# A change to a kernel

A Trainium2 kernel in Tile. Each change is traced through the code before it is run; then its result is given, and at the end why.

## The inputs

From the reference program:

~~~python
D_MODEL = 1024
BATCH = 1
SEQ = 512
DEPTH = 1
M_HEADS = 4
M_DV = 128
M_DQK = 64
M_CHUNK = 64
M_CONV = 4
A_HEADS = 8
A_DH = 64
IDX_HEADS = 8
IDX_DIM = 64
TOPK_MAX = 256
Q_BLOCK = 128
REL_BUCKETS = 32
REL_MAX_DIST = 128
D_FF = 2816
FFN_CONV = 3
EPS = 1e-6
M_WIDTH = M_HEADS * M_DV
A_WIDTH = A_HEADS * A_DH
D_MIX = M_WIDTH + A_WIDTH
IN_SIZES = (M_HEADS * M_DQK, M_HEADS * M_DQK, M_WIDTH, M_WIDTH, M_HEADS, M_HEADS,
            A_WIDTH, A_WIDTH, A_WIDTH, IDX_HEADS * IDX_DIM, IDX_DIM, IDX_HEADS)
D_IN = 2 * M_HEADS * M_DQK + 2 * M_WIDTH + 2 * M_HEADS + 3 * A_WIDTH + IDX_HEADS * IDX_DIM + IDX_DIM + IDX_HEADS
_first_inputs = first_inputs
_narrow_inputs = first_inputs
CHUNK = 64
SUB_CHUNK = 16
HG_DK = 128
HG_HEADS = D_MODEL // HG_DK
HG_DV = D_MODEL // HG_HEADS
HG_FD = HG_HEADS * HG_DK
HG_DI = HG_HEADS * HG_DV
LB_TAIL_LOGIT = 2.0
GM_BLOCK = 128
GM_WIDTH = D_MODEL
GM_GROUPS = 8
GM_CG = GM_WIDTH // GM_GROUPS
LN_EPS = 1e-5
RMS_EPS = 1e-6
def setup_inputs(seed=0):
    out = dict(first_inputs(seed))
    for name, value in second_inputs(seed + 1).items():
        if name != "x":
            out[name + "_2"] = value
    for name, value in third_inputs(seed + 2).items():
        if name != "x":
            out[name + "_3"] = value
    return out
def setup_inputs(seed=0):
    import zlib
    import numpy as np
    out = dict(_drawn_inputs(seed))
    spreads = {}
    factors = {'pool_scale_3': 3.314}
    for name, (base, spread) in spreads.items():
        noise = np.random.default_rng([zlib.crc32(name.encode()), seed]).standard_normal(out[name].shape)
        drawn = base * np.exp(spread * noise) if base else spread * noise
        out[name] = __import__('jax').numpy.asarray(drawn.astype(out[name].dtype))
    for name, factor in factors.items():
        out[name] = (out[name] * factor).astype(out[name].dtype)
    return out
~~~

## The kernel

This version passes the check below. Parts that the changes do not touch are left out, as marked.

~~~python
import math
from contextlib import ExitStack
import numpy as np
import concourse.bass as bass
import concourse.tile as tile
from concourse import mybir
from concourse._compat import with_exitstack
from concourse.masks import make_identity
F32 = mybir.dt.float32
F32R = mybir.dt.float32r
I32 = mybir.dt.int32
U32 = mybir.dt.uint32
# ... lines 13 to 15 left out
P = 128
S = 512
D = 1024
NT = S // P
KT = D // P
# ... lines 21 to 23 left out
N_EXP = 32
class Env:
    def __init__(self, ctx, tc):
        self.tc, self.nc = tc, tc.nc
        nc = self.nc
        self.cst = ctx.enter_context(tc.tile_pool(name="cst", bufs=1))
        self.wl = ctx.enter_context(tc.tile_pool(name="wl", bufs=3))
        self.wh = ctx.enter_context(tc.tile_pool(name="wh", bufs=2))
        self.wo = ctx.enter_context(tc.tile_pool(name="wo", bufs=2))
        self.psp = ctx.enter_context(tc.tile_pool(name="ps", bufs=8, space=bass.MemoryType.PSUM))
        self.dram = ctx.enter_context(tc.tile_pool(name="dr", bufs=1, space=bass.MemoryType.DRAM))
        self.ident = self.cst.tile([P, P], F32, name="ident")
        make_identity(nc, self.ident)
# ... lines 37 to 42 stand in the diff
    def ps(self, s="ps"):
# ... lines 44 to 54 stand in the diff
    def wblock(self, w, k0, nk, c0, n):
        src = w[k0 * P:(k0 + nk) * P, c0:c0 + n].rearrange("(k p) n -> p k n", p=P)
        return self.weights(lambda land: [(land[:, :nk, :n], src)], nk, n)
    def split(self, hi, lo, src, scale=None):
        nc = self.nc
        if scale is None:
            nc.scalar.activation(hi, src, AF.Copy)
            nc.vector.tensor_tensor(lo, src, hi.bitcast(F32), op=ALU.subtract)
        else:
            nc.scalar.activation(hi, src, AF.Copy, scale=scale)
            nc.vector.scalar_tensor_tensor(lo, src, scale, hi.bitcast(F32), op0=ALU.mult, op1=ALU.subtract)
    def slot(self, nm, dt=F32):
        return self.act.tile([P, 4, 512], dt, tag="b8", name=self.name(nm))
    def acts(self, k):
        out = []
        for _ in range((k + 3) // 4):
            hi = self.slot("ah", F32R)
            lo = self.slot("al", F32R)
            out.append((hi, lo))
        return out
    def mm3(self, out, st, mv, first, last):
        mm = self.nc.tensor.matmul
        mm(out, st[0], mv[0], start=first, stop=False)
        mm(out, st[1], mv[0], start=False, stop=False)
        mm(out, st[0], mv[1], start=False, stop=last)
    def gemm_tok(self, xs, K, w, c0, cn, consume):
        for cc in range(c0, c0 + cn, 512):
            n = min(512, c0 + cn - cc)
            acc = None
            for k0 in range(0, K, 4):
                nk = min(4, K - k0)
                hi, lo = self.wblock(w, k0, nk, cc, n)
                if acc is None:
                    acc = [self.ps("pa") for _ in range(NT)]
                xh, xl = xs[k0 // 4]
                for t in range(NT):
                    for k in range(nk):
                        ts = slice(t * P, (t + 1) * P)
                        self.mm3(acc[t][:, :n], (xh[:, k, ts], xl[:, k, ts]), (hi[:, k, :n], lo[:, k, :n]),
                                 k0 + k == 0, k0 + k == K - 1)
                    if k0 + nk == K:
                        consume(t, cc, n, acc[t])
    def gemm_feat(self, xs, K, w, c0, cn, consume):
        for cc in range(c0, c0 + cn, 512):
            n = min(512, c0 + cn - cc)
            self.feat_block(xs, K, lambda k0, nk: self.wblock(w, k0, nk, cc, n), n, cc, consume)
    def feat_block(self, xs, K, load, n, cc, consume):
        fts = [(f, min(P, n - f)) for f in range(0, n, P)]
        acc = None
        for k0 in range(0, K, 4):
            nk = min(4, K - k0)
            hi, lo = load(k0, nk)
            if acc is None:
                acc = [self.ps("pf") for _ in fts]
            xh, xl = xs[k0 // 4]
            for (f, m), a in zip(fts, acc):
                for k in range(nk):
                    self.mm3(a[:m, :], (hi[:, k, f:f + m], lo[:, k, f:f + m]), (xh[:, k, :], xl[:, k, :]),
# ... lines 113 to 115 left out
    def bcast(self, pool, src, n, tag):
        t = pool.tile([P, n], F32, tag=tag, name=self.name(tag))
        self.nc.sync.dma_start(t, src.rearrange("(o n) -> o n", o=1).broadcast_to([P, n]))
        return t
    def transpose_in(self, xs, t, src, k=KT):
        for g in range(0, k, 4):
            pt = self.ps("pt").rearrange("p (a b) -> p a b", a=4)
            for j in range(4):
                self.nc.tensor.transpose(pt[:, j, :], src[:, (g + j) * P:(g + j + 1) * P], self.ident)
            hi, lo = xs[g // 4]
            ts = slice(t * P, (t + 1) * P)
            self.split(hi[:, :, ts], lo[:, :, ts], pt)
    def rstd(self, pool, ssq, n, eps, tag):
# ... lines 129 to 133 left out
        nc.gpsimd.tensor_tensor(r, v, self.half[:shape[0], :].to_broadcast(shape), op=ALU.pow)
# ... lines 135 to 141 left out
    def layer_norm(self, pool, x, eps, out):
        nc = self.nc
        st = pool.tile([P, 2, 6], F32, tag="bn", name=self.name("bn"))
        for i in range(2):
            nc.vector.bn_stats(st[:, i, :], x[:, i * 512:(i + 1) * 512])
        mv = pool.tile([P, 2], F32, tag="mv", name=self.name("mv"))
        nc.vector.bn_aggr(mv, st)
        r = self.rstd(pool, mv[:, 1:2], 1, eps, "rs")
        nc.vector.tensor_scalar(out, x, mv[:, 0:1], r, op0=ALU.subtract, op1=ALU.mult)
M_H, M_DQK, M_DV, M_L = 4, 64, 128, 64
A_H = 8
def block1(e, a, res):
# ... lines 154 to 156 left out
    blk = ExitStack()
    e.act = blk.enter_context(tc.tile_pool(name="act", bufs=4))
    h = e.acts(KT)
    with ExitStack() as ph:
        tmp = ph.enter_context(tc.tile_pool(name="tmp1", bufs=2))
        sm = ph.enter_context(tc.tile_pool(name="sm1", bufs=2))
        gain = e.bcast(tmp, a["norm_mix"][0], D, "gain")
        for t in range(NT):
            xt = tmp.tile([P, D], F32, tag="xt", name=e.name("xt"))
# ... lines 166 to 169 left out
    with ExitStack() as ph:
        fm = ph.enter_context(tc.tile_pool(name="fm", bufs=12))
        mix = ph.enter_context(tc.tile_pool(name="mix", bufs=1))
        sm = ph.enter_context(tc.tile_pool(name="sm", bufs=2))
# ... lines 174 to 226 left out
        nc.scalar.activation(kx, pk2, AF.Copy, scale=kn)
# ... lines 228 to 237 left out
        back = t2("back")[:, :P]
# ... lines 239 to 242 left out
        for hh in range(0, A_H, 2):
# ... lines 244 to 294 left out
        nc.scalar.activation(ab, ab, AF.Exp, scale=-1.0)
# ... lines 296 to 312 left out
        nc.scalar.activation(emt, emt, AF.Exp, scale=-1.0)
# ... lines 314 to 372 left out
        for qt in range(NT):
# ... lines 374 to 378 left out
            for hh in range(A_H):
# ... lines 380 to 390 left out
                nm = sm.tile([P, 1], F32, tag="nm", name=e.name("nm"))
# ... lines 392 to 396 left out
                pt = t2("pt")
# ... lines 398 to 438 left out
        for t in range(NT):
            states(t)
            ts = slice(t * P, (t + 1) * P)
# ... lines 442 to 455 left out
            dn = sm.tile([P, 4], F32, tag="dn", name=e.name("dn"))
            pn = [e.ps("pn"), e.ps("pn")]
            for hh in range(4):
                p0 = 64 * (hh % 2)
                o = pn[hh % 2][:, (hh // 2) * 130:(hh // 2) * 130 + 130]
                nc.tensor.matmul(o, ex[:, hh, :], vx[:, t, hh, :], start=True, stop=False, skip_group_check=True)
                for i in range(2):
                    c = 2 * t + i
                    if c:
                        nc.tensor.matmul(o[i * 64:(i + 1) * 64, :],
                                         qs[hh // 2][p0:p0 + 64, t * P + i * 64:t * P + i * 64 + 64],
                                         st[hh // 2, c - 1][p0:p0 + 64, :], start=False, stop=True, skip_group_check=True)
            ab4 = sm.tile([P, 4], F32, tag="ab4", name=e.name("ab4"))
# ... lines 469 to 473 left out
            ss = sm.tile([P, 4], F32, tag="ss4", name=e.name("ss4"))
            for hh in range(4):
                o = pn[hh % 2][:, (hh // 2) * 130:(hh // 2) * 130 + 128]
                nc.scalar.activation(hm[:, hh * P:(hh + 1) * P], o, AF.Square, scale=dn[:, hh:hh + 1],
                                     accum_out=ss[:, hh:hh + 1])
            r4 = e.rstd(sm, ss, 128, 1e-6, "r4")
            nc.vector.tensor_tensor(r4, r4, dn, op=ALU.mult)
            for hh in range(4):
                o = pn[hh % 2][:, (hh // 2) * 130:(hh // 2) * 130 + 128]
                nc.vector.scalar_tensor_tensor(hm[:, hh * P:(hh + 1) * P], o, r4[:, hh:hh + 1],
                                               go[:, t, hh * P:(hh + 1) * P], op0=ALU.mult, op1=ALU.mult)
# ... lines 485 to 490 left out
        e.gemm_tok(cat, KT, a["w_out"][0], 0, D, add_x)
    with ExitStack() as ph:
        hid = ph.enter_context(tc.tile_pool(name="hid", bufs=1))
        tmp = ph.enter_context(tc.tile_pool(name="tmp2", bufs=2))
        sm = ph.enter_context(tc.tile_pool(name="sm2", bufs=2))
        NF = D_FF // P
        gain = e.bcast(tmp, a["norm_ffn"][0], D, "gain")
        h = e.acts(KT)
        for t in range(NT):
            y = tmp.tile([P, D], F32, tag="y", name=e.name("y"))
            e.rms(sm, x[:, t, :], gain, 1e-6, y)
# ... lines 502 to 504 left out
        rows = tmp.tile([2 * NF, 4, P], F32, name="rows")
        nc.sync.dma_start(rows[:, 0:3, :], a["ffn_conv_w"][0].rearrange("j (f p) -> f j p", p=P))
        nc.sync.dma_start(rows[:, 3, :], a["ffn_conv_b"][0].rearrange("(f p) -> f p", p=P))
        pc = e.ps("pc")
        for j in range(4):
            nc.tensor.transpose(pc[:, j * 44:(j + 1) * 44], rows[:, j, :], e.ident[:44, :44])
# ... lines 511 to 513 left out
        def conv(f, pz):
            y = tmp.tile([P, S], F32, tag="cy", name=e.name("cy"), bufs=4)
            nc.scalar.activation(y, pz, AF.Identity, bias=fb[:, f:f + 1], scale=fw[:, f, 2:3])
# ... lines 517 to 536 left out
        gain = e.bcast(tmp, a["norm_final"], D, "gain")
        def done(t):
            y = tmp.tile([P, D], F32, tag="y", name=e.name("y"))
            e.rms(sm, x[:, t, :], gain, 1e-6, y)
            nc.vector.tensor_copy(x[:, t, :], y)
        def add(t, cs, pz):
            nc.vector.tensor_tensor(x[:, t, cs], x[:, t, cs], pz, op=ALU.add)
        down(e, hd, NF, a["w_down"][0], add, done)
    blk.close()
    return x
class Ada:
    def __init__(self, e, a):
        nc = e.nc
        self.e, self.a = e, a
        self.cond = e.cst.tile([P, KT], F32, name="cond")
        nc.sync.dma_start(self.cond, a["c_2"][0].rearrange("(k p) -> p k", p=P))
        nc.scalar.activation(self.cond, self.cond, AF.Silu)
        self.one = e.cst.tile([P, 1], F32, name="one")
        nc.vector.memset(self.one, 1.0)
        e.mod = e.dram.tile([1, 6 * D], F32, name="mod")
    def step(self, pool, i):
        e, nc, a = self.e, self.e.nc, self.a
# ... lines 559 to 565 stand in the diff
                if k0 + k == 0:
                    nc.vector.tensor_scalar(acc, land[:, k, :], s, None, op0=ALU.mult)
                else:
                    nc.vector.scalar_tensor_tensor(acc, land[:, k, :], s, acc, op0=ALU.mult, op1=ALU.add)
        pm = e.ps("pada")
        nc.tensor.matmul(pm[:1, :], self.one, acc, start=True, stop=True)
        row = pool.tile([1, 512], F32, tag="row", name=e.name("row"))
        nc.sync.dma_start(row, a["b_ada_2"][:, cs])
# ... lines 574 to 576 left out
        nc.sync.dma_start(e.mod[:, cs], row)
def down(e, hd, NF, w, add, done):
    acc = [[e.ps("pdn") for _ in range(2)] for _ in range(NT)]
    for k0 in range(0, NF, 4):
        nk = min(4, NF - k0)
        (hh, hl), = e.acts(4)
        e.split(hh[:, :nk, :], hl[:, :nk, :], hd[:, k0:k0 + nk, :])
        blocks = [e.wblock(w, k0, nk, c, 512) for c in (0, 512)]
        last = k0 + nk == NF
        for t in range(NT):
            for c in range(2):
                for k in range(nk):
                    ts = slice(t * P, (t + 1) * P)
                    e.mm3(acc[t][c], (hh[:, k, ts], hl[:, k, ts]), (blocks[c][0][:, k, :], blocks[c][1][:, k, :]),
                          k0 + k == 0, k0 + k == NF - 1)
                if last:
                    add(t, slice(c * 512, c * 512 + 512), acc[t][c])
            if last:
                done(t)
HG = 8
ALPHA = float(2.0 ** 0.25)
def block2(e, a, x, res):
# ... lines 599 to 602 left out
    blk = ExitStack()
    e.act = blk.enter_context(tc.tile_pool(name="b8", bufs=12))
    def modulated(x, shift, scale, keep):
        h = e.acts(KT)
        with ExitStack() as ph:
            tmp = ph.enter_context(tc.tile_pool(name=e.name("tmp"), bufs=2))
            sm = ph.enter_context(tc.tile_pool(name=e.name("sm"), bufs=2))
            sh = e.bcast(tmp, e.mod[0, shift * D:(shift + 1) * D], D, "sh")
            sc = e.bcast(tmp, e.mod[0, scale * D:(scale + 1) * D], D, "sc")
            for t in range(NT):
# ... lines 613 to 615 left out
                e.layer_norm(sm, x[:, t, :], 1e-5, y)
# ... lines 617 to 622 left out
    with ExitStack() as ph:
        hp = ph.enter_context(tc.tile_pool(name="hp", bufs=1))
        t2p = ph.enter_context(tc.tile_pool(name="ht2", bufs=6))
        sm = ph.enter_context(tc.tile_pool(name="hsm", bufs=2))
        def t2(nm):
            return t2p.tile([P, S], F32, tag="t2", name=e.name(nm))
# ... lines 629 to 632 left out
        nc.vector.tensor_tensor(lg, lg, mx[:, None, :].to_broadcast([P, 2, HG]), op=ALU.subtract)
# ... lines 634 to 640 left out
        nw = e.bcast(hp, a["hgrn_norm_w_2"][0], P, "nw")
# ... lines 642 to 650 left out
        for i in range(2):
            z = hp.tile([P, NT, P], F32, name=f"sct{i}")
            nc.gpsimd.memset(z, 0.0)
            sct.append(z)
# ... lines 655 to 657 left out
        for i in range(2):
            z = hp.tile([P, 8, 5], F32, name=f"rf{i}")
            nc.gpsimd.memset(z, 0.0)
            rf.append(z)
        ya = e.acts(KT)
        go2 = res.tile([P, 2, NT, 512], F32, tag="res", name="go2")
        for g in range(2):
# ... lines 665 to 690 left out
            for j in range(4):
# ... lines 692 to 731 left out
                for t in range(NT):
                    ts = slice(t * P, (t + 1) * P)
# ... lines 734 to 745 left out
                        s1 = sm.tile([P, P], F32, tag="hs", name=e.name("hs"), bufs=6)
# ... lines 747 to 757 left out
                for t in range(NT):
                    ts = slice(t * P, (t + 1) * P)
# ... lines 760 to 765 left out
    with ExitStack() as ph:
        gp = ph.enter_context(tc.tile_pool(name="gp", bufs=1))
        tmp = ph.enter_context(tc.tile_pool(name="gt", bufs=2))
        sm = ph.enter_context(tc.tile_pool(name="gsm", bufs=2))
# ... lines 770 to 794 left out
        for t in range(NT):
# ... lines 796 to 798 left out
            for i in range(2):
                w = vv[i][:, t, :]
                cs = slice(i * 512, i * 512 + 512)
# ... lines 802 to 849 left out
    with ExitStack() as ph:
        hidp = ph.enter_context(tc.tile_pool(name="hid2", bufs=1))
        tmp = ph.enter_context(tc.tile_pool(name="ft", bufs=2))
        NF = D_FF // P
# ... lines 854 to 863 left out
        g2 = e.bcast(tmp, e.mod[0, 5 * D:6 * D], D, "gb")
        deepnorm(e, tc, x, a["ln2_w_2"][0], a["ln2_b_2"][0], lambda add, done: down(e, hd, NF, a["w_ffn_out_2"][0], add, done), g2)
    blk.close()
    return x
def out_proj(e, xs, w, add, done):
    def f(t, c, n, pz):
        add(t, slice(c, c + n), pz)
        if c + n == D:
            done(t)
    e.gemm_tok(xs, KT, w, 0, D, f)
def deepnorm(e, tc, x, w, b, product, gain):
    nc = e.nc
    with ExitStack() as ph:
        tmp = ph.enter_context(tc.tile_pool(name=e.name("dn"), bufs=1))
        sm = ph.enter_context(tc.tile_pool(name=e.name("dns"), bufs=2))
        wb = e.bcast(tmp, w, D, "dnw")
        bb = e.bcast(tmp, b, D, "dnb")
        def add(t, cs, pz):
            xt = x[:, t, cs]
            if gain is None:
                nc.vector.scalar_tensor_tensor(xt, xt, ALPHA, pz, op0=ALU.mult, op1=ALU.add)
            else:
                y = sm.tile([P, 512], F32, tag="dy", name=e.name("dy"))
                nc.vector.tensor_tensor(y, gain[:, cs], pz, op=ALU.mult)
                nc.vector.scalar_tensor_tensor(xt, xt, ALPHA, y, op0=ALU.mult, op1=ALU.add)
        def done(t):
            xt = x[:, t, :]
            e.layer_norm(sm, xt, 1e-5, xt)
            nc.vector.tensor_tensor(xt, xt, wb, op=ALU.mult)
            nc.vector.tensor_tensor(xt, xt, bb, op=ALU.add)
        product(add, done)
N_EXP, TOPK = 32, 4
LIM, SW = 7.0, 1.702
def block3(e, a, x, res, out):
    nc, tc = e.nc, e.tc
    blk = ExitStack()
    e.act = blk.enter_context(tc.tile_pool(name="b8c", bufs=8))
    with ExitStack() as ph:
        pp = ph.enter_context(tc.tile_pool(name="p3", bufs=1))
        tmp = ph.enter_context(tc.tile_pool(name="t3", bufs=3))
        xt = e.acts(KT)
        for t in range(NT):
            e.transpose_in(xt, t, x[:, t, :])
        cols = pp.tile([P, 4, 4], F32, name="cols")
        rows = pp.tile([16, P], F32, name="rows")
        nc.sync.dma_start(rows[0:12, :], a["conv_w_3"][0].rearrange("j (f p) -> (j f) p", p=P))
        nc.sync.dma_start(rows[12:16, :], a["pool_scale_3"][0].rearrange("(f p) -> f p", p=P))
        pc = e.ps("pc")
        nc.tensor.transpose(pc[:, :16], rows, e.ident[:16, :16])
# ... lines 913 to 921 left out
        cat = e.acts(KT)
        w_in = a["w_in_3"][0]
        bg, cg = e.slot("bg"), e.slot("cg")
        def keep(dst, c0):
            def f(c, m, pz):
                nc.scalar.activation(dst[:, (c - c0) // P, :], pz, AF.Copy)
            return f
        e.gemm_feat(xt, KT, w_in, 1024, 512, keep(cg, 1024))
        e.gemm_feat(xt, KT, w_in, 512, 512, keep(bg, 512))
# ... lines 931 to 940 left out
        e.gemm_feat(xt, KT, w_in, 1536, 512, got_v)
        def got_pool(c, m, pz):
# ... lines 943 to 945 left out
            nc.scalar.activation(v, pz, AF.Copy)
# ... lines 947 to 954 left out
            nc.vector.scalar_tensor_tensor(s, s, 1.0 / w, v, op0=ALU.mult, op1=ALU.subtract)
            py = e.ps("py")
            nc.tensor.matmul(py, pm[:, g, :], s, start=True, stop=True)
            e.split(cat[0][0][:, g, :], cat[0][1][:, g, :], py, cols[:, 3, g:g + 1])
        e.gemm_feat(xt, KT, w_in, 0, 512, got_pool)
        deepnorm(e, tc, x, a["ln1_g_3"][0], a["ln1_b_3"][0],
                 lambda add, done: out_proj(e, cat, a["w_out_3"][0], add, done), None)
    blk.close()
# ... lines 963 to 973 stand in the diff
        tc = e.tc
        self.ctx = ExitStack()
        self.xd = e.dram.tile([S, D], F32, name="x3d")
        self.yd = e.dram.tile([N_EXP * P, D], F32, name="yd")
        self.posd = e.dram.tile([N_EXP, P, NT], F32, name="posd")
        self.ged = e.dram.tile([N_EXP, P, NT], F32, name="ged")
    def close(self):
        self.ctx.close()
    def route(self):
        e, nc, a, x, cp = self.e, self.e.nc, self.a, self.x, self.cp
        ph = ExitStack()
        tmp = ph.enter_context(e.tc.tile_pool(name="rt", bufs=2))
        E = N_EXP
# ... lines 987 to 989 left out
        rb = e.bcast(tmp, a["router_b_3"][0], E, "rb")
        upper = cp.tile([P, P], F32, name="upper")
        ones = cp.tile([P, P], F32, name="ones")
# ... lines 993 to 998 left out
        self.slot1 = cp.tile([P, P], F32, name="slot1")
        nc.gpsimd.iota(self.slot1, pattern=[[1, P]], base=1, channel_multiplier=0, allow_small_or_imprecise_dtypes=True)
        self.tok = cp.tile([P, NT], F32, name="tok")
        nc.gpsimd.iota(self.tok, pattern=[[P, NT]], base=0, channel_multiplier=1, allow_small_or_imprecise_dtypes=True)
        self.gates = cp.tile([P, NT, TOPK], F32, name="gates")
        self.pos1 = cp.tile([P, E, NT], F32, name="pos1")
        self.row = cp.tile([P, NT, TOPK], I32, name="row")
        self.gT = cp.tile([E, S], F32, name="gT")
        mask = cp.tile([P, NT, E], F32, name="mask")
        for t in range(NT):
            nc.sync.dma_start(xdv[:, t, :], x[:, t, :])
            xt = tmp.tile([P, KT, P], F32, tag="xt", name=e.name("xt"))
            for g in range(2):
                pt = e.ps("pt").rearrange("p (a b) -> p a b", a=4)
                for j in range(4):
                    nc.tensor.transpose(pt[:, j, :], x[:, t, (4 * g + j) * P:(4 * g + j + 1) * P], e.ident)
                nc.scalar.activation(xt[:, 4 * g:4 * g + 4, :], pt, AF.Copy)
            pl = e.ps("pl")
            for k in range(KT):
                nc.tensor.matmul(pl[:, :E], xt[:, k, :], rw[:, k, :], start=k == 0, stop=k == KT - 1)
# ... lines 1019 to 1026 left out
            hot = tmp.tile([P, TOPK, E], F32, tag="hot", name=e.name("hot"), bufs=4)
            nc.vector.tensor_tensor(hot, ie[:, None, :].to_broadcast([P, TOPK, E]),
                                    fi[:, :, None].to_broadcast([P, TOPK, E]), op=ALU.is_equal)
            nc.vector.tensor_reduce(mask[:, t, :], hot.rearrange("p k e -> p e k"), axis=AX.X, op=ALU.add)
# ... lines 1031 to 1034 left out
            nc.vector.scalar_tensor_tensor(self.pos1[:, :, t], pp[:, :E], 1.0, mask[:, t, :], op0=ALU.add, op1=ALU.mult)
            nm = tmp.tile([P, 1], F32, tag="nm", name=e.name("nm"))
            nc.vector.tensor_scalar(nm, m8[:, 0:1], -1.0, None, op0=ALU.mult)
            sx = tmp.tile([P, 1], F32, tag="sx", name=e.name("sx"))
            gt = tmp.tile([P, TOPK], F32, tag="gt", name=e.name("gt"))
            nc.scalar.activation(gt, m8[:, :TOPK], AF.Exp, bias=nm, accum_out=sx)
# ... lines 1041 to 1043 left out
            nc.vector.tensor_tensor(hr, hot, self.pos1[:, None, :, t].to_broadcast([P, TOPK, E]), op=ALU.mult)
# ... lines 1045 to 1050 left out
            nc.gpsimd.tensor_tensor(hr, hot, gt[:, :, None].to_broadcast([P, TOPK, E]), op=ALU.mult)
# ... lines 1052 to 1054 left out
            nc.sync.dma_start(self.posd[:, :, t].rearrange("e p -> p e"), self.pos1[:, :, t])
            pg = e.ps("pg")
            nc.tensor.transpose(pg[:E, :P], ge, e.ident)
            nc.vector.tensor_copy(self.gT[:, t * P:(t + 1) * P], pg[:E, :P])
        pn = e.ps("pn")
        for t in range(NT):
            nc.tensor.matmul(pn[:, :E], ones, mask[:, t, :], start=t == 0, stop=t == NT - 1)
        most = tmp.tile([1, 1], F32, tag="most", name="most")
        nc.vector.tensor_reduce(most, pn[0:1, :E], axis=AX.X, op=ALU.max)
        self.count = cp.tile([1, E + 1], I32, name="count")
        nc.vector.tensor_copy(self.count[:, :E], pn[0:1, :E])
        nc.vector.tensor_copy(self.count[:, E:], most)
# ... lines 1067 to 1072 stand in the diff
            for c in range(2):
                pb = e.ps("pb")
                nc.tensor.matmul(pb, self.gT[:, t * P:(t + 1) * P], bd[:, c * 512:(c + 1) * 512], start=True, stop=True)
                xs = x[:, t, c * 512:(c + 1) * 512]
                nc.vector.scalar_tensor_tensor(xs, xs, ALPHA, pb, op0=ALU.mult, op1=ALU.add)
# ... lines 1078 to 1084 stand in the diff
        for t in range(NT):
            nc.tensor.matmul(pi[:, :1], hot[:, t, :], self.tok[:, t:t + 1], start=t == 0, stop=t == NT - 1)
        idx = self.wp.tile([P, 1], I32, tag="idx", name=e.name("idx"))
        nc.vector.tensor_copy(idx, pi[:, :1])
        xg = self.wp.tile([P, D], F32, tag="xg", name=e.name("xg"))
        nc.gpsimd.indirect_dma_start(out=xg, out_offset=None, in_=self.xd,
                                     in_offset=bass.IndirectOffsetOnAxis(ap=idx[:, :1], axis=0))
        return xg, hot
    def turn(self, src, nm, scale=None):
        e, nc = self.e, self.e.nc
        pt = e.ps("pt").rearrange("p (a b) -> p a b", a=4)
        for j in range(4):
            nc.tensor.transpose(pt[:, j, :], src[:, j * P:(j + 1) * P], e.ident)
        hi = self.wp.tile([P, 4, P], F32R, tag=nm + "h", name=e.name(nm), bufs=4)
        lo = self.wp.tile([P, 4, P], F32R, tag=nm + "l", name=e.name(nm), bufs=4)
        e.split(hi, lo, pt, scale)
        return hi, lo
    def glu(self, pg, pu):
        e, nc = self.e, self.e.nc
        g = self.wp.tile([P, 512], F32, tag="g", name=e.name("g"))
        nc.vector.tensor_scalar(g, pg, LIM, None, op0=ALU.min)
        nc.scalar.activation(g, g, AF.Silu, scale=SW)
        u = self.wp.tile([P, 512], F32, tag="u", name=e.name("u"))
        nc.vector.tensor_scalar(u, pu, LIM, -LIM, op0=ALU.min, op1=ALU.max)
# ... lines 1109 to 1159 stand in the diff
    def crowded(self):
        e, nc, tc, a, x = self.e, self.e.nc, self.e.tc, self.a, self.x
        most = nc.values_load(self.count[0:1, N_EXP:], min_val=0, max_val=S)
        with tc.If(most > P):
            with tc.For_i(0, N_EXP, 1) as i, ExitStack() as ph:
                pool = ph.enter_context(tc.tile_pool(name="cr", bufs=1))
                cnt = pool.tile([1, 1], I32, name="cnt")
                nc.sync.dma_start(cnt, self.cd[:, bass.ds(i, 1)])
# ... lines 1168 to 1171 left out
    def rest(self, i, r):
        e, nc, tc, a, x = self.e, self.e.nc, self.e.tc, self.a, self.x
        one = bass.ds(i, 1)
        with ExitStack() as ph:
            self.wp = ph.enter_context(tc.tile_pool(name=f"cw{r}", bufs=2))
            pos = self.wp.tile([P, NT], F32, tag="pos", name=e.name("pos"))
            nc.sync.dma_start(pos, self.posd[one].rearrange("o p t -> p (o t)"))
            gate = self.wp.tile([P, NT], F32, tag="gate", name=e.name("gate"))
            nc.sync.dma_start(gate, self.ged[one].rearrange("o p t -> p (o t)"))
            nc.vector.tensor_scalar(pos, pos, -float(r * P), None, op0=ALU.add)
            xg, hot = self.slots(pos)
            xt = [self.flip(xg[:, g * 512:(g + 1) * 512]) for g in range(2)]
            def product(w, n, src, c, bias):
                b = self.wp.tile([P, 512], F32, tag="cb", name=e.name("cb"))
                if bias is not None:
# ... lines 1187 to 1193 stand in the diff
                        nc.tensor.matmul(p, src[k0 // 4][:, k, :], land[:, k, :], start=k0 + k == 0, stop=k0 + k == 7)
                if bias is not None:
                    nc.vector.tensor_tensor(b, b, p, op=ALU.add)
                else:
                    nc.scalar.activation(b, p, AF.Copy, scale=1.0 / SW)
                return b
            ht = []
            for f in range(2):
                g = product("w_gate_up_3", 2 * D, xt, f * 512, "b_gate_up_3")
                u = product("w_gate_up_3", 2 * D, xt, D + f * 512, "b_gate_up_3")
                ht.append(self.flip(self.glu(g, u)))
            back = self.flip(None, [(hot[:, t, :], gate[:, t:t + 1]) for t in range(NT)])
            for f in range(2):
                y = product("w_down_3", D, ht, f * 512, None)
                for t in range(NT):
                    pz = e.ps("pz")
                    nc.tensor.matmul(pz, back[:, t, :], y, start=True, stop=True)
                    xs = x[:, t, f * 512:(f + 1) * 512]
                    nc.vector.tensor_tensor(xs, xs, pz, op=ALU.add)
    def flip(self, src, parts=None):
        e, nc = self.e, self.e.nc
        out = self.wp.tile([P, 4, P], F32, tag="flip", name=e.name("flip"), bufs=5)
        pt = e.ps("pt").rearrange("p (a b) -> p a b", a=4)
        for j in range(4):
            if parts is None:
                part = src[:, j * P:(j + 1) * P]
            else:
                part = self.wp.tile([P, P], F32, tag="part", name=e.name("part"))
                nc.vector.tensor_scalar(part, parts[j][0], parts[j][1], None, op0=ALU.mult)
            nc.tensor.transpose(pt[:, j, :], part, e.ident)
        nc.scalar.activation(out, pt, AF.Copy)
        return out
    def combine(self, pool, t):
        e, nc, x = self.e, self.e.nc, self.x
        for k in range(TOPK):
            yk = pool.tile([P, D], F32, tag="yk", name=e.name("yk"), bufs=4)
            nc.gpsimd.indirect_dma_start(out=yk, out_offset=None, in_=self.yd,
# ... lines 1231 to 1287 stand in the diff
                  * np.float32(16)).astype(np.int32)
    b = np.where(d < 16, d, np.minimum(large, 31))
    hot = np.zeros((32, 384), np.float32)
    hot[b, np.arange(384)] = 1.0
    hot[31] -= 1.0
    return hot
def load_x(e, a, pool):
    x = pool.tile([P, NT, D], F32, tag="res", name="xres")
    src = a["x"][0].rearrange("(t p) d -> p t d", p=P)
    for t in range(NT):
        e.nc.sync.dma_start(x[:, t, :], src[:, t, :])
    return x
@with_exitstack
def tile_blocks(ctx, tc, a, out, stages=(1, 2, 3)):
    e = Env(ctx, tc)
    res = ctx.enter_context(tc.tile_pool(name="res", bufs=1))
    x = block1(e, a, res) if 1 in stages else load_x(e, a, res)
    if 2 in stages:
        if 1 not in stages:
            with tc.tile_pool(name="adat", bufs=2) as tmp:
# ... lines 1308 to 1315 left out
INPUTS = [
# ... lines 1317 to 1321 left out
    "ln1_g_3", "ln1_b_3", "router_w_3", "router_b_3", "w_gate_up_3", "b_gate_up_3", "w_down_3", "b_down_3",
    "ln2_g_3", "ln2_b_3", "ple_proj_3", "ple_gate_w_3", "ple_gate_b_3", "ln3_g_3", "ln3_b_3",
]
def kernel(**inputs):
# ... lines 1326 to 1330 left out
    a = {n: nc.dram_tensor(n, v.shape, mybir.dt.from_np(v.dtype), kind="ExternalInput").ap() for n, v in arrays.items()}
# ... lines 1332 to 1336 left out
~~~

## The check

Each version is built for the chip and then run in the instruction-level simulator with its race detector on. The run must end, and the outputs must be finite and agree with the reference within bounds. A version can fail by a data race, a semaphore race, a deadlock, NaN or inf, wrong values, a read of memory that it has not written, or a refusal by the build. The simulator fills memory that was never written with NaN and refuses most reads of bytes that still belong to an earlier tile. Tile gives a tile its slot at its first write; tiles of one tag take their slots in the order in which the code first writes them, while other ready work may be reordered; a deadlock over slots is found when the kernel is built. The race detector takes semaphore waits and drains, with what follows from them, as order. Queue order serves between TensorE's matmuls and transposes, except in the row-tile case below; on another engine it does not order a compute instruction's write after an earlier compute instruction's read, whatever the distance. It also counts as data races, when nothing orders them, two engines on one PSUM bank and 32-partition quadrant, reads included; two matmuls from different row tiles of one tiling mode into one bank and quadrant; and two Pool instructions in which different Q7 cores both read or both write the same 16 partitions, the cores being counted from each operand's start partition. A wait on an engine's compute instruction covers its earlier compute instructions. Most reads of SBUF or PSUM bytes last written under another tensor's name are refused, padding included.

## Change 1, to the kernel above

~~~diff
--- before.py
+++ after.py
@@ -37,6 +37,13 @@
         self.half = self.cst.tile([P, 1], F32, name="half")
         nc.gpsimd.memset(self.half, -0.5)
         self.n = 0
+        self.rings = {"wl": [self.wl] * 3, "wh": [self.wh] * 2, "wo": [self.wo] * 2}
+        self.at = dict.fromkeys(self.rings, 0)
+    def ring(self, nm, dt=F32):
+        pools = self.rings[nm]
+        pool = pools[self.at[nm] % len(pools)]
+        self.at[nm] += 1
+        return pool.tile([P, 4, 512], dt, tag=nm, name=self.name(nm))
     def name(self, s):
         self.n += 1
         return f"{s}_{self.n}"
@@ -44,11 +51,11 @@
         return self.psp.tile([P, 512], F32, tag="ps", name=self.name(s))
     def weights(self, srcs, nk, n):
         nc = self.nc
-        land = self.wl.tile([P, 4, 512], F32, tag="wl", name=self.name("wl"))
+        land = self.ring("wl")
         for dst, src in srcs(land):
             nc.sync.dma_start(dst, src)
-        hi = self.wh.tile([P, 4, 512], F32R, tag="wh", name=self.name("wh"))
-        lo = self.wo.tile([P, 4, 512], F32R, tag="wo", name=self.name("wo"))
+        hi = self.ring("wh", F32R)
+        lo = self.ring("wo", F32R)
         nc.scalar.activation(hi[:, :nk, :n], land[:, :nk, :n], AF.Copy)
         nc.vector.tensor_tensor(lo[:, :nk, :n], land[:, :nk, :n], hi[:, :nk, :n].bitcast(F32), op=ALU.subtract)
         return hi, lo
@@ -559,7 +566,7 @@
         cs = slice(i * 512, (i + 1) * 512)
         acc = pool.tile([P, 512], F32, tag="ada", name=e.name("ada"))
         for k0 in (0, 4):
-            land = e.wl.tile([P, 4, 512], F32, tag="wl", name=e.name("wl"))
+            land = e.ring("wl")
             nc.sync.dma_start(land, a["w_ada_2"][0, k0 * P:(k0 + 4) * P, cs].rearrange("(k p) n -> p k n", p=P))
             for k in range(4):
                 s = self.cond[:, k0 + k:k0 + k + 1]
@@ -963,11 +970,10 @@
     with tc.tile_pool(name="plp", bufs=1) as pool:
         m = Moe(e, a, x, pool)
         m.route()
-        p = Ple(e, a, pool)
         m.crowded()
         m.run()
         m.close()
-        p.run(m, out)
+        ple(e, a, m, out)
 class Moe:
     def __init__(self, e, a, x, pool):
         self.e, self.a, self.x, self.cp = e, a, x, pool
@@ -1067,6 +1073,15 @@
         cd = e.dram.tile([1, E], I32, name="cd")
         nc.sync.dma_start(cd, self.count[:, :E])
         self.cd = cd
+        self.bgu = cp.tile([2 * E, 2 * D], F32R, name="bgu")
+        land = tmp.tile([2 * E, 2 * D], F32, tag="bl", name="bl")
+        for i in range(2):
+            nc.sync.dma_start(land[i * E:(i + 1) * E, :], a["b_gate_up_3"][0])
+        nc.scalar.activation(self.bgu, land, AF.Copy)
+        nc.vector.tensor_tensor(self.bgu[E:, :], land[E:, :], self.bgu[E:, :].bitcast(F32), op=ALU.subtract)
+        self.sel = cp.tile([2 * E, E], F32R, name="sel")
+        for i in range(2):
+            nc.vector.tensor_copy(self.sel[i * E:(i + 1) * E, :], e.ident[i * E:(i + 1) * E, i * E:(i + 1) * E])
         bd = tmp.tile([E, D], F32, tag="bd", name="bd")
         nc.sync.dma_start(bd, a["b_down_3"][0])
         for t in range(NT):
@@ -1078,7 +1093,7 @@
         ph.close()
     def slots(self, pos):
         e, nc = self.e, self.e.nc
-        hot = self.wp.tile([P, NT, P], F32, tag="hot", name=e.name("hot"))
+        hot = self.wp.tile([P, NT, P], F32, tag="hot", name=e.name("hot"), bufs=1)
         nc.vector.tensor_tensor(hot, self.slot1[:, None, :].to_broadcast([P, NT, P]),
                                 pos[:, :, None].to_broadcast([P, NT, P]), op=ALU.is_equal)
         pi = e.ps("pi")
@@ -1109,51 +1124,52 @@
         nc.vector.scalar_tensor_tensor(g, u, 1.0, g, op0=ALU.add, op1=ALU.mult)
         return g
     def run(self):
-        e, nc, a = self.e, self.e.nc, self.a
+        e, nc = self.e, self.e.nc
         self.wp = self.ctx.enter_context(e.tc.tile_pool(name="mw", bufs=2))
-        E = N_EXP
-        bgu = self.cp.tile([2 * E, 2 * D], F32R, name="bgu")
-        land = self.wp.tile([2 * E, 2 * D], F32, tag="bl", name="bl", bufs=1)
-        for i in range(2):
-            nc.sync.dma_start(land[i * E:(i + 1) * E, :], a["b_gate_up_3"][0])
-        nc.scalar.activation(bgu, land, AF.Copy)
-        nc.vector.tensor_tensor(bgu[E:, :], land[E:, :], bgu[E:, :].bitcast(F32), op=ALU.subtract)
-        sel = self.cp.tile([2 * E, E], F32R, name="sel")
-        for i in range(2):
-            nc.vector.tensor_copy(sel[i * E:(i + 1) * E, :], e.ident[i * E:(i + 1) * E, i * E:(i + 1) * E])
+        more = {}
+        for nm, n in (("wl", 2), ("wh", 3), ("wo", 3)):
+            pool = self.ctx.enter_context(e.tc.tile_pool(name="m" + nm, bufs=n))
+            more[nm] = e.rings[nm] + [pool] * n
+        rings, e.rings, e.at = e.rings, more, dict.fromkeys(more, 0)
         xg, _ = self.slots(self.pos1[:, 0, :])
-        for i in range(E):
-            xs = [self.turn(xg[:, g * 512:(g + 1) * 512], "x") for g in range(2)]
-            if i + 1 < E:
-                xg, _ = self.slots(self.pos1[:, i + 1, :])
-            self.expert(i, xs, sel[:, i:i + 1].to_broadcast([2 * E, P]), bgu)
-    def block(self, w, xs, k0, c0, acc, last):
-        e = self.e
-        hi, lo = e.wblock(w, k0, 4, c0, 512)
-        for k in range(4):
-            e.mm3(acc, (xs[k0 // 4][0][:, k, :], xs[k0 // 4][1][:, k, :]), (hi[:, k, :], lo[:, k, :]),
-                  False, last and k == 3)
-    def expert(self, i, xs, pick, bgu):
-        e, nc, a = self.e, self.e.nc, self.a
-        wgu, wd = a["w_gate_up_3"][0, i], a["w_down_3"][0, i]
-        hs = []
-        for f in range(2):
-            acc = []
-            for c in (f * 512, D + f * 512):
-                p = e.ps("pgu")
-                nc.tensor.matmul(p, pick, bgu[:, c:c + 512], start=True, stop=False)
-                for k0 in (0, 4):
-                    self.block(wgu, xs, k0, c, p, k0 == 4)
-                acc.append(p)
-            hs.append(self.turn(self.glu(*acc), "h", 1.0 / SW))
-        y = self.wp.tile([P, D], F32, tag="y", name=e.name("y"))
+        hs = None
+        for i in range(N_EXP + 1):
+            if i < N_EXP:
+                xs = [self.turn(xg[:, g * 512:(g + 1) * 512], "x") for g in range(2)]
+                if i + 1 < N_EXP:
+                    xg, _ = self.slots(self.pos1[:, i + 1, :])
+                h0 = self.up(i, xs, 0)
+            if i:
+                self.down(i - 1, hs)
+            if i < N_EXP:
+                hs = [h0, self.up(i, xs, 1)]
+        e.rings, e.at = rings, dict.fromkeys(rings, 0)
+    def up(self, i, xs, f):
+        e, nc = self.e, self.e.nc
+        w = self.a["w_gate_up_3"][0, i]
+        acc = []
+        for c in (f * 512, D + f * 512):
+            p = e.ps("pgu")
+            nc.tensor.matmul(p, self.sel[:, i:i + 1].to_broadcast([2 * N_EXP, P]), self.bgu[:, c:c + 512],
+                             start=True, stop=False)
+            for k0 in (0, 4):
+                hi, lo = e.wblock(w, k0, 4, c, 512)
+                xh, xl = xs[k0 // 4]
+                for k in range(4):
+                    e.mm3(p, (xh[:, k, :], xl[:, k, :]), (hi[:, k, :], lo[:, k, :]), False, k0 + k == 7)
+            acc.append(p)
+        return self.turn(self.glu(*acc), "h", 1.0 / SW)
+    def down(self, i, hs):
+        e, nc = self.e, self.e.nc
+        w = self.a["w_down_3"][0, i]
+        y = self.wp.tile([P, D], F32, tag="y", name=e.name("y"), bufs=1)
         acc = [e.ps("pd") for _ in range(2)]
         for k0 in (0, 4):
             for f in range(2):
-                hi, lo = e.wblock(wd, k0, 4, f * 512, 512)
+                hi, lo = e.wblock(w, k0, 4, f * 512, 512)
+                hh, hl = hs[k0 // 4]
                 for k in range(4):
-                    e.mm3(acc[f], (hs[k0 // 4][0][:, k, :], hs[k0 // 4][1][:, k, :]), (hi[:, k, :], lo[:, k, :]),
-                          k0 + k == 0, k0 + k == 7)
+                    e.mm3(acc[f], (hh[:, k, :], hl[:, k, :]), (hi[:, k, :], lo[:, k, :]), k0 + k == 0, k0 + k == 7)
         for f in range(2):
             nc.scalar.activation(y[:, f * 512:(f + 1) * 512], acc[f], AF.Copy)
         nc.gpsimd.dma_start(self.yd[i * P:(i + 1) * P, :], y)
@@ -1187,7 +1203,7 @@
                     nc.sync.dma_start(b, a[bias][0, one, c:c + 512].broadcast_to([P, 512]))
                 p = e.ps("pc")
                 for k0 in (0, 4):
-                    land = e.wl.tile([P, 4, 512], F32, tag="wl", name=e.name("wl"))
+                    land = e.ring("wl")
                     nc.sync.dma_start(land, a[w][0, one, k0 * P:(k0 + 4) * P, c:c + 512]
                                       .rearrange("o (k p) n -> p (o k) n", p=P))
                     for k in range(4):
@@ -1231,57 +1247,56 @@
                                          in_offset=bass.IndirectOffsetOnAxis(ap=self.row[:, t, k:k + 1], axis=0))
             nc.vector.scalar_tensor_tensor(x[:, t, :], yk, self.gates[:, t, k:k + 1], x[:, t, :],
                                            op0=ALU.mult, op1=ALU.add)
-class Ple:
-    def __init__(self, e, a, pool):
-        self.e, self.a, self.pool = e, a, pool
-        nc = e.nc
+def ple(e, a, moe, out):
+    nc, tc, x = e.nc, e.tc, moe.x
+    with ExitStack() as ph:
+        pool = ph.enter_context(tc.tile_pool(name="plt", bufs=1))
+        sm = ph.enter_context(tc.tile_pool(name="plsm", bufs=2))
+        rows = [e.bcast(pool, a[n][0], D, n) for n in ("ln2_g_3", "ln2_b_3", "ple_gate_b_3", "ln3_g_3", "ln3_b_3")]
         hi = pool.tile([P, 2, S], F32R, name="ph")
         lo = pool.tile([P, 2, S], F32R, name="pl")
         for t in range(NT):
-            pt = pool.tile([P, 256], F32, tag="pt", name=e.name("pt"))
+            pt = sm.tile([P, 256], F32, tag="pt", name=e.name("pt"))
             nc.sync.dma_start(pt, a["p_3"][0, 0, t * P:(t + 1) * P, :])
             pz = e.ps("pz").rearrange("p (a b) -> p a b", a=4)
             for j in range(2):
                 nc.tensor.transpose(pz[:, j, :], pt[:, j * P:(j + 1) * P], e.ident)
             ts = slice(t * P, (t + 1) * P)
             e.split(hi[:, :, ts], lo[:, :, ts], pz[:, :2, :])
-        self.proj = pool.tile([P, NT, D], F32, name="proj")
-        def got(t, c, n, pz):
-            nc.scalar.activation(self.proj[:, t, c:c + n], pz, AF.Copy)
-        e.gemm_tok([(hi, lo)], 2, a["ple_proj_3"][0], 0, D, got)
-    def weights(self, pool):
-        self.w = {}
-        for c in range(2):
+        proj = pool.tile([P, NT, D], F32, name="proj")
+        def got_p(t, c, n, pz):
+            nc.scalar.activation(proj[:, t, c:c + n], pz, AF.Copy)
+        e.gemm_tok([(hi, lo)], 2, a["ple_proj_3"][0], 0, D, got_p)
+        def norm(t, g, b):
+            xt = x[:, t, :]
+            e.layer_norm(sm, xt, 1e-5, xt)
+            nc.vector.tensor_tensor(xt, xt, g, op=ALU.mult)
+            nc.gpsimd.tensor_tensor(xt, xt, b, op=ALU.add)
+        w = {}
+        for c in (0, 512):
             for k0 in (0, 4):
-                self.w[c, k0] = self.e.wblock(self.a["ple_gate_w_3"][0], k0, 4, c * 512, 512)
-    def run(self, moe, out):
-        e, nc, a, tc, x = self.e, self.e.nc, self.a, self.e.tc, moe.x
-        with ExitStack() as ph:
-            pool = ph.enter_context(tc.tile_pool(name="plt", bufs=1))
-            sm = ph.enter_context(tc.tile_pool(name="plsm", bufs=2))
-            rows = [e.bcast(pool, a[n][0], D, n) for n in ("ln2_g_3", "ln2_b_3", "ple_gate_b_3", "ln3_g_3", "ln3_b_3")]
-            def norm(t, g, b):
-                xt = x[:, t, :]
-                e.layer_norm(sm, xt, 1e-5, xt)
-                nc.vector.tensor_tensor(xt, xt, g, op=ALU.mult)
-                nc.gpsimd.tensor_tensor(xt, xt, b, op=ALU.add)
-            e.act = ph.enter_context(tc.tile_pool(name="b8p", bufs=4))
-            xs = e.acts(KT)
-            for t in range(NT):
-                moe.combine(sm, t)
-                norm(t, rows[0], rows[1])
-                e.transpose_in(xs, t, x[:, t, :])
-            def got(t, c, n, pz):
-                cs = slice(c, c + n)
+                w[c, k0] = e.wblock(a["ple_gate_w_3"][0], k0, 4, c, 512)
+        e.act = ph.enter_context(tc.tile_pool(name="b8p", bufs=4))
+        xs = e.acts(KT)
+        for t in range(NT):
+            ts = slice(t * P, (t + 1) * P)
+            moe.combine(sm, t)
+            norm(t, rows[0], rows[1])
+            e.transpose_in(xs, t, x[:, t, :])
+            for c in (0, 512):
+                cs = slice(c, c + 512)
+                pz = e.ps("pz")
+                for k in range(KT):
+                    (xh, xl), (hi, lo) = xs[k // 4], w[c, k // 4 * 4]
+                    j = k % 4
+                    e.mm3(pz, (xh[:, j, ts], xl[:, j, ts]), (hi[:, j, :], lo[:, j, :]), k == 0, k == KT - 1)
                 g = sm.tile([P, 512], F32, tag="g", name=e.name("g"))
                 nc.vector.tensor_tensor(g, pz, rows[2][:, cs], op=ALU.add)
                 nc.scalar.activation(g, g, AF.Sigmoid)
-                nc.gpsimd.tensor_tensor(g, g, self.proj[:, t, cs], op=ALU.mult)
+                nc.gpsimd.tensor_tensor(g, g, proj[:, t, cs], op=ALU.mult)
                 nc.vector.scalar_tensor_tensor(x[:, t, cs], x[:, t, cs], ALPHA, g, op0=ALU.mult, op1=ALU.add)
-                if c + n == D:
-                    norm(t, rows[3], rows[4])
-                    nc.sync.dma_start(out[t * P:(t + 1) * P, :], x[:, t, :])
-            e.gemm_tok(xs, KT, a["ple_gate_w_3"][0], 0, D, got)
+            norm(t, rows[3], rows[4])
+            nc.sync.dma_start(out[ts, :], x[:, t, :])
 def rel_hot():
     d = np.maximum(255 - np.arange(384), 0)
     large = 16 + (np.log(np.maximum(d, 1).astype(np.float32) / np.float32(16)) / np.float32(math.log(8))
~~~

### Trace

1. The hunks, in order.
 - `Env` gains `rings`, `at` and `ring()`. `weights` takes `land`, `hi`, `lo` from it (tags wl, wh, wo, each [P,4,512], 8192 bytes).
 - `Ada.step` takes its `land` from the ring.
 - block3's tail: `Ple` is no longer built before `crowded`; `ple(e, a, m, out)` runs after `m.close()`.
 - `route`: `bgu`, `land` and `sel` are built here, in `cp` and `tmp`.
 - `slots`: `hot` gets bufs=1.
 - `run`: three further pools (mwl 2, mwh 3, mwo 3), ring lists swapped and restored, and a skewed loop over `up` and `down`; `y` gets bufs=1.
 - `product` in `rest` takes `land` from the ring.
 - `ple` makes the projection, loads four gate weight blocks into `w`, then runs one loop over t.

2. Ring in blocks 1 and 2. `self.rings = {"wl": [self.wl] * 3, "wh": [self.wh] * 2, ...}`: every entry of a list is the same pool, so calls 0, 1, 2 for wl all reach `self.wl`, tag "wl", bufs 3. wh and wo stay at two slots. Allocation is as before. `Ada.step` writes the whole of `land` by DMA before reading it. Nothing changes there.

3. `route` constants. `land` is [64, 2048] fp32, both halves filled by DMA with the [32, 2048] bias. `bgu` is written on partitions 0..63 by the activation, then 32..63 become the residual, all operands starting at partition 32. `sel` rows 0..31 come from ident[0:32, 0:32] and rows 32..63 from ident[32:64, 32:64], both identities. `cp` outlives `run`. Each byte is written under its own name before the matmul, and Tile orders the DMA, ACT and DVE accesses. Closed.

4. Can `hot` with bufs=1 block? In `run`, `slots` reads hot in four matmuls and the return is dropped by `xg, _`. The next `hot` waits for those four only. In `rest`, one `slots` call is made per pool and `hot` is read by `back`; no second hot exists in that pool. No cycle.

5. `run`, rings. wl list: 3 + 2 = 5 entries over two pools with 3 and 2 slots; wh and wo: 2 + 3 = 5. Call 0 and 1 of wh use e.wh, 2, 3, 4 use mwh, 5 returns to e.wh slot 0. Each block's `hi`, `lo` are used by its own matmuls right after creation, so reuse five calls later waits only on earlier work.

6. `run`, skew. i=0: xs, slots(1), h0 = up(0,0); no down; hs=[h0, up(0,1)]. i=1: up(1,0), down(0,hs), up(1,1). Tag "hh" has bufs 4: at i=1, up(1,0) takes the third slot, down(0) reads the first two, up(1,1) takes the fourth. At i=2, up(2,0) reuses slot 0, last read by down(0), already issued. i=32: only down(31, hs). `i < N_EXP` guards the rest. Tag "xh" has 4 slots with two per expert: i=2 reuses those of i=0, whose readers precede. `h0` in i=32 is not used. PSUM: pi, pgu two, pt, pd two, all tag "ps" with 8 slots, and each is evacuated before eight newer ones follow. `yd` rows i*128..: `down(i - 1, ...)` writes rows of expert i-1. Correct.

7. Operands in `up`. The matmul with `self.sel[:, i:i + 1].to_broadcast([64, P])` has K=64, start=True over the full 512 columns; then 24 matmuls add, with stop at k0+k == 7. `down` starts at k 0 and stops at 7 per accumulator. One group per bank. Legal.

8. Space in `run`, printed tiles. wl+wh+wo 57344; new pools 8 × 8192 = 65536, giving 122880. res 16384 gives 139264. mw: hot 2048, idx 64, xg 8192, four turn tags × 4 × 2048 = 32768, g 4096, u 4096, y 4096: 55360, giving 194624. cp: bgu 8192, sel 128, slot1, upper, ones, pos1, mask 2560, gT 2048, tok, gates, row, count about 320: 13248, giving 207872. cst printed about 608: 208480. The Trainium skill's SBUF page gives about 208 KiB usable, 212992 bytes. Some 4500 bytes remain; left-out cst or cp tiles could matter, but the printed ones fit.

9. Restore: `e.rings, e.at = rings, dict.fromkeys(rings, 0)`. After `run`, wh again means e.wh with two slots and wo e.wo with two. mwl, mwh and mwo are closed by `m.close()`.

10. `ple`, projection. Tiles hi and lo are written by four splits over all t; `gemm_tok` with K=2 makes one block per cc, c=0 and 512. Its acc are four per cc, consumed at once. Its two blocks are released by their own matmuls. Closed.

11. `ple`, gate weights: `for c in (0, 512): for k0 in (0, 4): w[c, k0] = e.wblock(...)`. How many must live together? Four hi and four lo. First writes on tag "wh" go (0,0) slot A, (0,4) slot B, (512,0), (512,4). The third needs A free, so all readers of w[0,0] done. Its readers are `e.mm3(pz, ..., (hi[:, j, :], lo[:, j, :]), ...)` at c=0 for t=0, 1, 2 and 3.

12. Could reordering let all c=0 work go first? At t=0, c=0 reads w[0,0] and w[0,4] and can run. The next "ps" tile is t=0, c=512, whose first write is the matmul with w[512,0], which waits for slot A. The next ones, the two "pt" tiles of transpose_in at t=1 and then pz of t=1, c=0, also carry tag "ps". Tiles of one tag are first written in code order, so t=1's pz cannot be written before t=0's c=512 pz. So w[0,0]'s reader at t=1 waits for w[512,0], whose first write waits for that reader. That closes a cycle on wh, whatever the eight PSUM slots allow.

13. Do the x accesses offer a way out? No: t=1 also passes through `e.transpose_in(xs, t, ...)`, itself behind the same tag order. wl with three slots does not help either, since `land` is freed after the split but hi has no slot.

14. Remaining places: `combine`, `norm` and the output DMA per t touch x[:, t, :] in program order under tracked dependencies; `product` in `rest` runs before `run` with the original rings, three wl slots, fine. 

15. Weighing: the space sum in `run` is tight but closes on the printed tiles. The gate blocks need four live slots out of two and fail on every schedule. Forecast: the build reports a deadlock over the wh/wo slots in `ple`.

Verdict before the run: it deadlocks (chance of passing: 3 in 100).

### Result

The version deadlocked.

~~~text
DeadlockException: Deadlock detected!
Tile wh_4121_22753 (needed by I-22755, InstActivation from kernel.py::59) is waiting for a slot of tag 'wh' of pool 'wh' (bufs=2); all of that tag's slots are held by wh_4115_22741, wh_4118_22747.
If the tiles on a line above must be live at the same time, raise bufs= for their tag or give some of them another tag.
  line 1348, in kernel: with tile.TileContext(nc) as tc:
~~~

## Trying a fix

Steps 11 and 12 found it. Three names per `weights` call make `wh_4115` and `wh_4118` the c=0 blocks and `wh_4121` the block (512, 0), whose activation finds both slots of `wh` held. Four slots each are needed in `wh` and `wo`; narrower `xs` tiles make room.

~~~diff
--- before.py
+++ after.py
@@ -1274,14 +1274,19 @@
             nc.gpsimd.tensor_tensor(xt, xt, b, op=ALU.add)
         w = {}
+        rings, more = e.rings, dict(e.rings)
+        for nm in ("wh", "wo"):
+            more[nm] = rings[nm] + [ph.enter_context(tc.tile_pool(name="p" + nm, bufs=2))] * 2
+        e.rings = more
         for c in (0, 512):
             for k0 in (0, 4):
                 w[c, k0] = e.wblock(a["ple_gate_w_3"][0], k0, 4, c, 512)
-        e.act = ph.enter_context(tc.tile_pool(name="b8p", bufs=4))
-        xs = e.acts(KT)
+        e.rings = rings
         for t in range(NT):
             ts = slice(t * P, (t + 1) * P)
             moe.combine(sm, t)
             norm(t, rows[0], rows[1])
-            e.transpose_in(xs, t, x[:, t, :])
+            xs = [tuple(sm.tile([P, 4, P], F32R, tag=nm, name=e.name(nm), bufs=4) for nm in ("xh", "xl"))
+                  for _ in range(2)]
+            e.transpose_in(xs, 0, x[:, t, :])
             for c in (0, 512):
                 cs = slice(c, c + 512)
@@ -1290,5 +1295,5 @@
                     (xh, xl), (hi, lo) = xs[k // 4], w[c, k // 4 * 4]
                     j = k % 4
-                    e.mm3(pz, (xh[:, j, ts], xl[:, j, ts]), (hi[:, j, :], lo[:, j, :]), k == 0, k == KT - 1)
+                    e.mm3(pz, (xh[:, j, :], xl[:, j, :]), (hi[:, j, :], lo[:, j, :]), k == 0, k == KT - 1)
                 g = sm.tile([P, 512], F32, tag="g", name=e.name("g"))
                 nc.vector.tensor_tensor(g, pz, rows[2][:, cs], op=ALU.add)
~~~

Four consecutive calls now reach four distinct slots in each of `wh` and `wo`, so no gate block waits for another. The two pools add 32768 bytes; dropping `b8p` frees 32768, and the xh and xl tags take 16384. On printed tiles `ple` totals about 204700 of about 212,800 bytes, below the 208480 of `run`. The main risks are left-out tiles and a fault elsewhere that the deadlock hid. Chance of passing: 84 in 100.

The patched version passed the check.

The pass confirms that the patched version builds and agrees with the reference; it was not run on a chip. The patch cures the fault for the check. No run tested the wider `wo` or the narrower `xs` alone. "no gate block waits for another" is too wide: `wl` keeps three slots, so the fourth `land` waits for the first block's split. Given up: transposed x for all four t at once; xh and xl hold two.

## Why change 1 failed

A tile kept for every trip of a loop holds its slot until the last trip's reader, and tiles of one tag are first written in code order. Both rules are Tile's, and the check finds the resulting deadlock at build. Before the change `gemm_tok` made each gate block and ran its matmuls for all four t before the next block's, so two slots were enough.

On a chip. The build stops while the instructions are being ordered, so no program exists and nothing reaches a chip.

The trace in hindsight. The forecast was right. Steps 11 and 12 decided it, and they hold. The message confirms the wh half; the wo half was not run alone, since the build stopped on wh and the patch widened both. Step 8 left open whether left-out `cst` or `cp` tiles would overflow `run`. The patched version leaves `run` and its tiles as they were and passed, so that space suffices, and the skewed loop and the early bias constants of steps 3 to 7 pass with it. That the narrower `xs` tiles were needed for space rests on the printed sizes; no run shows it.

To carry over. When weight blocks are hoisted out of a loop and kept for all its trips, count how many are live at once against the slots of each tag that the helper uses at that point, including after a temporary ring has been restored. Then check whether the last reader of the first block lies behind a tile whose first write needs a later block.
